# A change to a kernel

A Trainium2 kernel in raw Bass. Each change is traced through the code before it is run; then its result is given, and at the end why.

## The inputs

From the reference program:

~~~python
D_MODEL = 1024
BATCH = 1
SEQ = 1024
DEPTH = 1
DEC_BATCH = 8
DEC_SEQ = 4
PAST_LEN = 4096
PAGE_SIZE = 128
C_CONV = D_MODEL
CONV_WIDTH = 31
N_HEADS = 8
QK_NOPE = 128
QK_ROPE = 64
V_DIM = 128
Q_LORA = 384
KV_LORA = 256
ROPE_THETA = 10000.0
Q_BLOCK = 128
ATTN_SCALE = (QK_NOPE + QK_ROPE) ** -0.5
D_FF = 2816
FFN_CONV_WIDTH = 3
DN_ALPHA = (2.0 * DEPTH) ** 0.25
DN_BETA = (8.0 * DEPTH) ** -0.25
LN_EPS = 1e-5
RMS_EPS = 1e-6
SPLIT_Q = 2 * C_CONV
SPLIT_KV = SPLIT_Q + Q_LORA
SPLIT_KR = SPLIT_KV + KV_LORA
SPLIT_GATE = SPLIT_KR + QK_ROPE
IN_WIDTH = SPLIT_GATE + 2 * D_MODEL
POOL_NUM, POOL_DEN = 5, 4
kernel_name = 'hybrid_conformer_mla_convffn_deepnorm_step'
~~~

The reference program's inputs, by name, type and shape:

~~~text
x_prompt: float32 [1, 1024, 1024]
x_sample: float32 [8, 4, 1024]
cache_kv_latent: float32 [1, 320, 128, 256]
cache_k_rope: float32 [1, 320, 128, 64]
state_conv: float32 [1, 8, 30, 1024]
state_ffn_conv: float32 [1, 8, 2, 5632]
page_table: int32 [8, 32]
w_in: float32 [1, 1024, 4800]
b_in: float32 [1, 4800]
conv_dw_w: float32 [1, 31, 1024]
conv_dw_b: float32 [1, 1024]
conv_ln_g: float32 [1, 1024]
conv_ln_b: float32 [1, 1024]
w_conv_out: float32 [1, 1024, 1024]
q_norm_g: float32 [1, 384]
w_uq: float32 [1, 384, 1536]
kv_norm_g: float32 [1, 256]
w_uk: float32 [1, 256, 8, 128]
w_uv: float32 [1, 256, 8, 128]
w_mla_out: float32 [1, 1024, 1024]
w_mix_out: float32 [1, 1024, 1024]
ln1_g: float32 [1, 1024]
ln1_b: float32 [1, 1024]
w_up: float32 [1, 1024, 5632]
ffn_dw_w: float32 [1, 3, 5632]
ffn_dw_b: float32 [1, 5632]
w_down: float32 [1, 2816, 1024]
ln2_g: float32 [1, 1024]
ln2_b: float32 [1, 1024]
~~~

## The kernel

This version passes the check below. Parts that the changes do not touch are left out, as marked.

~~~python
from contextlib import ExitStack
import numpy as np
import concourse.bass as bass
from concourse import mybir
F32 = mybir.dt.float32
F32R = mybir.dt.float32r
BF16 = mybir.dt.bfloat16
I32 = mybir.dt.int32
ALU = mybir.AluOpType
ACT = mybir.ActivationFunctionType
AX = mybir.AxisListType
P = 128
D = 1024
S = 1024
NB, NT = 8, 4
NS = NB * NT
T = S + NS
CW = 31
FW = 3
H = 8
DN, DR, DV = 128, 64, 128
# ... lines 22 to 25 left out
SCALE = (DN + DR) ** -0.5
# ... lines 27 to 34 left out
CH = T // 3
# ... lines 36 to 44 left out
def program(nc, A, O):
    ctx = ExitStack()
    with ctx:
# ... lines 48 to 64 left out
        RAW, HL = 2, 4
        R0 = 4480
        wraw = at("wraw", [P, RAW, D], F32, R0)
        whi = at("whi", [P, HL, D], F32R, R0 + 8192)
        wlo = at("wlo", [P, HL, D], F32R, R0 + 24576)
# ... lines 70 to 72 left out
        N2 = N1C + MT
# ... lines 74 to 92 left out
        Z = R1 + 4 * XB
# ... lines 94 to 109 left out
        psx = [ctx.enter_context(nc.psum_tensor(f"ps{n}", [P, 3, 512], F32)) for n in "ab"]
# ... lines 111 to 131 left out
        cs = at("cs", [P, T], F32, X0 + 59136)
# ... lines 133 to 141 left out
        qrt = at("qrt", [P, T], F32, X0 + 8448)
        qrf = at("qrf", [P, T], F32, X0 + 63360)
        qrb = at("qrb", [P, T], F32, X0 + 25344)
# ... lines 145 to 153 left out
        qsr = at("qsr", [P, H, NS], F32, Z + 26112)
# ... lines 155 to 248 left out
        w_used = sem("w_used")
        free = [sem(f"acc_read_{n}") for n in "ab"]
# ... lines 251 to 276 left out
        proj_done = sem("q_projected")
        proj_hi = sem("head_hi_done")
        qr_t = sem("q_rope_terms")
        qr_lo = sem("q_rope_lo_done")
# ... lines 281 to 286 left out
        pt_lo = sem("prob_lo_done")
        pv_done = sem("pv_done")
        o_read = sem("pv_read")
# ... lines 290 to 374 left out
        U2 = list(uses)
# ... lines 376 to 405 left out
        def slot3(t, n):
            return t[:, n % t.shape[1], :].rearrange("p (k c) -> p k c", c=P)
        def split(x):
            return x.rearrange("p (c n) -> p c n", n=CH)
# ... lines 410 to 456 left out
        def _(sp):
            def load(n, src):
                sp.wait_ge(lo_done, n + 1)
                sp.dma_start(slot3(wraw, n % RAW), src).then_inc(raw_in[n % RAW], 16)
# ... lines 461 to 492 left out
            with sp.Fori(1, MT) as m:
# ... lines 494 to 498 left out
                sp.dma_start(wrow[:, :], A["w_mix_out"][0, bass.ds(m * P, P), :]).then_inc(wr_in, 16)
# ... lines 500 to 513 left out
            sp.wait_ge(w_used, N1C + HL)
# ... lines 515 to 521 left out
            sp.dma_start(cs[:, :], A["c_rope"]).then_inc(cs_in, 16)
# ... lines 523 to 531 left out
            with sp.Fori(0, H // 2) as i:
                for s in range(2):
                    h = 2 * i + s
                    sp.wait_ge(lo_done, 2 * h + (N2 + 1))
                    s0, s1_ = slot3(wraw, N2), wraw[:, (N2 + 1) % RAW, 0:4 * P].rearrange("p (k n) -> p k n", k=2)
                    sp.dma_start(s0[:, 0:3, :], uq[:, :, bass.ds(2 * i * HQ + s * HQ, DN)]).then_inc(raw_in[0], 16)
# ... lines 538 to 541 left out
                    sp.dma_start(s0[:, 6:8, :], uk[:, :, bass.ds(2 * i * DN + s * DN, DN)]).then_inc(hq_in, 16)
                    if s == 0:
                        sp.wait_ge(lo_done, 2 * h + (N2 + 2))
                        for k in range(2):
                            sp.dma_start(s1_[:, k, :], uv[:, k, bass.ds(2 * i * DV, 2 * DV)]).then_inc(raw_in[1], 16)
            sp.wait_ge(qr_t, 3 * H)
# ... lines 548 to 593 left out
            def ffn_load(g, kind):
# ... lines 595 to 601 left out
                else:
# ... lines 603 to 605 left out
                    sp.dma_start(slot3(wraw, ns), w_up_v[:, :, cols]).then_inc(raw_in[ns % RAW], 16)
# ... lines 607 to 640 left out
        def _(act):
            def hi(n):
                act.wait_ge(raw_in[n % RAW], 16 * (n // RAW + 1))
                act.wait_ge(w_used, n + 1)
                nc.scalar.activation(whi[:, n % HL, :], wraw[:, n % RAW, :], ACT.Copy).then_inc(hi_done, 1)
# ... lines 646 to 680 left out
            for m in range(MT):
                s = m % 2
                past = lambda t: 1 if m >= CSUM and t % 2 == 0 else 0
                for t in range(4):
                    act.wait_ge(raw_in[t % RAW], 32 * m + 16 * ((t + 2) // 2 + 1))
                    act.wait_ge(w_used, 4 * m + (t + 3))
                    nc.scalar.activation(whi[:, (t + 2) % HL, :], wraw[:, t % RAW, :], ACT.Copy
                                         ).then_inc(hi_done, 1)
                    act.wait_ge(w_used, 4 * m + (HL + t + 1))
# ... lines 690 to 730 left out
                if m == CSUM - 1:
                    act.wait_ge(cl_p, 1)
                    nc.scalar.activation(split(stat[:, :]), acc(0), ACT.Copy, scale=1.0 / (2 * P)).then_inc(free[0], 1)
            def read_z(name, k, j, v):
                hi(N1B + k + 2)
                q, n = ring[name]
                act.wait_ge(w_used, N1B + k + HL + 1)
# ... lines 738 to 742 left out
            def stat_read(name, k, dst, scale, eps=None):
                q, n = ring[name]
                act.wait_ge(stat_done, k)
                if eps is None:
                    nc.scalar.activation(split(dst), acc(q), ACT.Copy, scale=scale).then_inc(free[q], 1)
                else:
                    nc.scalar.activation(split(dst), acc(q), ACT.Sqrt, scale=scale, bias=eps).then_inc(free[q], 1)
# ... lines 750 to 796 left out
            def hi_head(h, s):
                act.wait_ge(raw_in[0], 16 * h + 16 * (N2 // RAW + 1))
                act.wait_ge(hq_in, 32 * h + (32 if s else 48))
                act.wait_ge(w_used, 2 * h + (N2 + 1))
                nc.scalar.activation(whi[:, (N2 + 2 * s) % HL, :], wraw[:, 0, :], ACT.Copy).then_inc(hi_done, 1 + s)
            def hi_head_v(h):
                act.wait_ge(raw_in[1], 16 * h + 16 * (N2 // RAW + 2))
                act.wait_ge(w_used, 2 * h + (N2 + 2))
                nc.scalar.activation(whi[:, (N2 + 1) % HL, 0:4 * P], wraw[:, 1, 0:4 * P], ACT.Copy).then_inc(hi_done, 1)
            def latent_rows(ts):
                for t in ts:
# ... lines 808 to 812 left out
                    nc.scalar.activation(orow[j][0:n, :], pst[0:n, j, 0:KL + DR], ACT.Copy).then_inc(orow_r, 1)
# ... lines 814 to 817 left out
            def latent_rows_of_samples():
                for k in range(2):
                    nc.scalar.activation(cnr[:, k * P:(k + 1) * P], pst[0:NS, k, 320:320 + P], ACT.Copy)
                nc.scalar.activation(kr8[:, :], pst[0:NS, 0, 448:448 + DR], ACT.Copy).then_inc(orow_r, 1)
# ... lines 822 to 840 left out
            nc.scalar.activation(kr2[0:DR, :], zbuf[0:DR, 2, :], ACT.Copy).then_inc(rms_h, 1)
            nc.scalar.activation(kr2[DR:P, :], zbuf[0:DR, 2, :], ACT.Copy).then_inc(rms_h, 1)
# ... lines 843 to 858 left out
            latent_rows_of_samples()
            nc.scalar.activation(cnT[:, :, :], zbuf[:, 0:2, S:], ACT.Copy)
            nc.scalar.activation(krT[0:DR, :], zbuf[0:DR, 2, S:], ACT.Copy).then_inc(orow_r, 1)
            def cum(i):
                return i if i < 4 else 4 + 2 * (i - 4)
            def act_project(h, s, piece):
                if piece == "rope":
                    act.wait_ge(orow_r, 10)
# ... lines 867 to 876 stand in the diff
                act.wait_ge(proj_done, 2 * h + 1)
                for to, p0, n in ((0, DR, DR), (DR, DR + 32, 32), (DR + 32, DR, 32)):
                    ins = nc.scalar.activation(split(qrb[to:to + n, :]), psx[0][p0:p0 + n, :, 0:CH], ACT.Copy, scale=SCALE)
                ins.then_inc(free[0], 2)
            def act_values(h, i2, r):
                act.wait_ge(pv_done, 4 * h + 1)
                if r < 3:
                    act.wait_ge(va_done, 3 * i2 + (r + 1))
                else:
                    act.wait_ge(w_used, 2 * h + (N2 + HL + 2))
                nc.scalar.activation(vh[:, 2 * r:2 * r + 2, :, :].rearrange("p k e n -> p (k e n)"), psx[r % 2][:, 2, :], ACT.Copy
                                     ).then_inc(proj_hi, 1)
            def act_exp_row(h, i):
                act.wait_ge(mx_done, 8 * h + (i + 1))
                act.wait_ge(t_done, 12 * h + (cum(i - 2) + 3 if i >= 3 else (1, 3, 1)[i]))
# ... lines 892 to 894 left out
            def act_prob(h, q):
                for g in range(cum(q + 1) - cum(q)):
                    nb = min(4, q + 1 - 4 * g)
                    act.wait_ge(t_done, 12 * h + (cum(q) + g + 4))
                    act.wait_ge(pv_done, 4 * h + (q // 2 + 1))
                    bank = (cum(q) + g) % 2
                    nc.scalar.activation(pth[:, 4 * g:4 * g + nb, (q % 2) * P:(q % 2 + 1) * P],
                                         pst[:, bank, 0:nb * P].rearrange("p (k n) -> p k n", n=P), ACT.Copy
                                         ).then_inc(pt_hi, 1)
            def act_out(h, a_):
                act.wait_ge(pv_done, 4 * h + (a_ + 2))
                nc.scalar.activation(vt[:, bass.ds(h, 1), a_ * 2 * P:(a_ + 1) * 2 * P].rearrange("p o n -> p (o n)"),
                                     psx[PVB[a_]][:, 2, 0:2 * P], ACT.Copy).then_inc(o_read, 1)
            def act_head(h, s, more, i2):
                for i in range(8):
                    act_exp_row(h, i)
                    if i >= 2:
                        act_prob(h, i - 2)
                    if i <= 3 and s == 0:
                        act_values(h, i2, i)
                    if i in (4, 6):
                        act_out(h, i // 2 - 2)
                    if i == 3 and more:
                        hi_head(h + 1, 1 - s)
                        if s:
# ... lines 920 to 934 stand in the diff
                                             psx[r // 2][:, r % 2, :], ACT.Copy).then_inc(ql_r, 1)
                act_out(h, 3)
            act.sem_inc(o_read, 2)
            q, n = ring["ya7"]
            act.wait_ge(free[q], n + 2)
            act_second_rope(0)
            for piece in ("rope", "query", "key"):
                act_project(0, 0, piece)
# ... lines 943 to 954 left out
            def act_exp(b):
                act.wait_ge(mf_done, 3 * b + 3)
                act.wait_ge(spt_done, b + 1)
                nc.scalar.activation(ex[:, 0:1024], pst[:, :, :].rearrange("p r n -> p (r n)"), ACT.Exp,
                                     bias=nmg[:, bass.ds(b, 1)],
                                     accum_out=lsg[:, 0, bass.ds(b, 1)])
                nc.scalar.activation(ex[:, 1024:], sn[:, :], ACT.Exp, bias=nmg[:, bass.ds(b, 1)],
                                     accum_out=lsg[:, 1, bass.ds(b, 1)]).then_inc(ex_done, 1)
# ... lines 963 to 1000 left out
            values_hi(range(MT - 1), slice(EARLY, S))
            act.wait_ge(cm_p, 3)
            nc.scalar.activation(olr[:, 0, :], psx[1][:, 0, 0:KL], ACT.Copy).then_inc(cm_a, 1)
            values_hi((MT - 1,), slice(EARLY, S))
# ... lines 1005 to 1010 left out
            nc.scalar.activation(vt[:, :, S:], pst[:, 0, 0:H * NS].rearrange("p (h n) -> p h n", h=H), ACT.Copy
                                 ).then_inc(vs_read, 1)
            act.wait_ge(vs_read, 1)
            nc.scalar.activation(vth[:, :, S:], vt[:, :, S:], ACT.Copy).then_inc(vh_done, 1)
# ... lines 1015 to 1065 left out
            def ffn_hi(g, kind):
# ... lines 1067 to 1077 left out
                act.wait_ge(w_used, n + 1)
                nc.scalar.activation(whi[:, ns % HL, :], wraw[:, ns % RAW, :], ACT.Copy).then_inc(hi_done, 1)
# ... lines 1080 to 1094 left out
            def act_ffn(g):
                for kind in kinds(g):
# ... lines 1097 to 1109 left out
                    act.wait_ge(w_used, n + (HL + 1))
                    nc.scalar.activation(split(ue[v][:, FW - 1:]), acc(v), ACT.Copy).then_inc(free[v], 1)
# ... lines 1112 to 1142 left out
        def _(pool):
            pool.sem_inc(lo_done, RAW)
            def lo(n):
                pool.wait_ge(hi_done, n + 1)
                nc.gpsimd.tensor_tensor(wlo[:, n % HL, :], wraw[:, n % RAW, :], whi[:, n % HL, :].bitcast(F32),
# ... lines 1148 to 1153 left out
            def centre(m):
# ... lines 1155 to 1157 left out
                if m:
                    pool.wait_ge(cl_g, CG[f"d{m}"])
                    first = u[:, 0, :] if m == 1 else s1[:, :]
                    step(f"p{m}", nc.gpsimd.tensor_tensor(s1[:, :], first, u[:, m, :], ALU.add))
            def add_squares(m):
                pool.wait_ge(cl_s, CS[f"sq{m}"])
                step(f"q{m}", nc.gpsimd.tensor_tensor(tmp[1][:, :], tmp[1][:, :], tmp[0][:, :], ALU.add))
            def x_tile(k):
# ... lines 1166 to 1168 left out
                nc.gpsimd.tensor_tensor(tmp[k % 2][:, :], xh[:, k, :].bitcast(F32), xl[:, k, :].bitcast(F32), ALU.add
# ... lines 1170 to 1172 left out
                if k:
                    first = tmp[0] if k == 1 else stat
                    nc.gpsimd.tensor_tensor(stat[:, :], first[:, :], tmp[k % 2][:, :], ALU.add).then_inc(x_sum, 1)
# ... lines 1176 to 1206 left out
            for n in range(N1C, N2):
                lo(n)
            with pool.Fori(0, H // 2) as i:
                for s in range(2):
                    for v, w in ((0, D), (1, 4 * P)):
                        if s and v:
                            continue
                        n = N2 + 2 * s + v
                        pool.wait_ge(hi_done, 4 * i + (n + 1))
                        nc.gpsimd.tensor_tensor(wlo[:, n % HL, 0:w], wraw[:, v, 0:w],
                                                whi[:, n % HL, 0:w].bitcast(F32), ALU.subtract).then_inc(lo_done, 1 + s)
            kv_rows = A["cache_kv_latent"].rearrange("l g (a r) c -> (l g a) (r c)", r=8)
            kr_rows = A["cache_k_rope"].rearrange("l g (a r) c -> (l g a) (r c)", r=8)
            def gather_rope(b, g):
                if b:
                    pool.wait_ge(ct_done, 8 * (b - 1) + 2 * g + 1)
                pool.indirect_dma_start(kb[:, 8 * g:8 * g + 8, :].rearrange("p t c -> p (t c)"), None, kr_rows,
                                        bass.IndirectOffsetOnAxis(ap=idx[:, b, g:g + 1], axis=0)).then_inc(k_in[g], 16)
            def gather_latent(b, g):
                if b >= 2:
                    pool.wait_ge(spv_done, 2 * (b - 2) + 1 + g // 2)
                pool.indirect_dma_start(cb[b % 2][:, 8 * g:8 * g + 8, :].rearrange("p t c -> p (t c)"), None, kv_rows,
# ... lines 1229 to 1235 stand in the diff
                gather_rope(0, g)
            pool.wait_ge(s_done, 8 * H)
            for g in range(3):
                gather_latent(0, g)
            pool.wait_ge(ql_t, 4)
            gather_latent(0, 3)
            for b in range(1, NB):
                for g in range(3):
# ... lines 1244 to 1259 left out
            def split_ahead(n, ns):
                pool.wait_ge(hi_done, n + 3)
                nc.gpsimd.tensor_tensor(wlo[:, (ns + 2) % HL, :], wraw[:, (ns + 2) % RAW, :],
                                        whi[:, (ns + 2) % HL, :].bitcast(F32), ALU.subtract).then_inc(lo_done, 1)
            def low(c):
                for k in (1, 3, 5, 7):
                    if k < 4:
# ... lines 1267 to 1269 left out
                        nc.gpsimd.tensor_scalar(res[:, k, part3(c)], res[:, k, part3(c)], vec[:, V_L1B + k:V_L1B + k + 1],
                                                None, ALU.add).then_inc(l1_g, 1)
# ... lines 1272 to 1274 left out
                    if c == 0 and k == 1:
                        pool.wait_ge(w_used, N5 + HL)
# ... lines 1277 to 1292 left out
            for i, t in enumerate(Y_TURN):
                if t not in Y_BY_VECTOR:
                    n, y = (P if t < 8 else NS), yrow[i % 4]
                    pool.wait_ge(y_n, i + 1)
                    nc.gpsimd.tensor_tensor(y[0:n, :], y[0:n, :], b2[0:n, :], ALU.add).then_inc(y_b, 1)
        @block.vector
        def _(dve):
# ... lines 1300 to 1312 left out
            with dve.Fori(0, MT // 2) as i:
                for s in range(2):
# ... lines 1315 to 1322 left out
                    link(nc.vector.tensor_copy(wtap[:, s, 0:CW],
                                               cwv[:, :].rearrange("p (k m) -> p m k", m=MT)[:, bass.ds(m, 1), :]
# ... lines 1325 to 1374 left out
            step("p", nc.vector.tensor_tensor(s1[:, :], s1[:, :], u[:, MT - 1, :], ALU.add))
            dve.wait_ge(cl_s, CS[f"sq{MT - 1}"])
            step("q", nc.vector.tensor_tensor(tmp[1][:, :], tmp[1][:, :], tmp[0][:, :], ALU.add))
            dve.wait_ge(cl_p, CP["t"] + 1)
            sums, squares_ = (pst[0:ST, 0, x:x + 3 * SUB] for x in (480, 480 + 3 * SUB))
            step("a", nc.vector.tensor_scalar(c_mean[0:ST, :], sums, 1.0 / D, None, ALU.mult))
            dve.wait_ge(cl_v, CV["a"])
            step("b", nc.vector.tensor_tensor(c_sq[0:ST, :], c_mean[0:ST, :], c_mean[0:ST, :], ALU.mult))
            dve.wait_ge(cl_v, CV["b"])
            step("v", nc.vector.scalar_tensor_tensor(out=c_var[0:ST, :], in0=squares_, scalar=1.0 / D, in1=c_sq[0:ST, :],
                                                     op0=ALU.mult, op1=ALU.subtract))
# ... lines 1386 to 1388 left out
            step("f", nc.vector.scalar_tensor_tensor(out=c_nmr[0:ST, :], in0=c_mean[0:ST, :], scalar=-1.0,
                                                     in1=c_rstd[0:ST, :], op0=ALU.mult, op1=ALU.mult))
            dve.wait_ge(cl_s, CS["br2"])
            for m in range(MT + 1):
                if m < MT:
                    step(f"u{m}", nc.vector.tensor_tensor(u[:, m, :], u[:, m, :], stat[:, :], ALU.mult))
                    dve.wait_ge(cl_v, CV[f"u{m}"])
                    step(f"n{m}", nc.vector.tensor_tensor(u[:, m, :], u[:, m, :], s1[:, :], ALU.add))
# ... lines 1397 to 1403 left out
            def merge_a(m):
                q, n = ring[f"ya{m}"]
                dve.wait_ge(w_used, N1C + m + HL + 1)
                dve.wait_ge(ga_in[m % 2], 16 * (m // 2 + 1))
                dve.wait_ge(ma_out[m % 2], 16 * (m // 2 + 1))
                nc.vector.tensor_tensor(split(stg[m % 2][:, :]), acc(q), split(gab[m % 2][:, :]), ALU.mult
# ... lines 1410 to 1412 left out
            for a, b in ((0, 1), (2, 3)):
                dve.wait_ge(rms_sq, b + 1)
                nc.vector.tensor_tensor(sqb[:, a, :], sqb[:, a, :], sqb[:, b, :], ALU.add).then_inc(rms_add, 1)
            dve.wait_ge(rms_sq, 5)
            dve.wait_ge(rms_add, 2)
            nc.vector.tensor_tensor(sqb[:, 2, :], sqb[:, 2, :], sqb[:, 4, :], ALU.add).then_inc(rms_add, 1)
# ... lines 1419 to 1425 left out
            for k in range(2):
                nc.vector.scalar_tensor_tensor(out=zbuf[:, k, :], in0=zbuf[:, k, :], scalar=vec[:, V_KG + k:V_KG + k + 1],
                                               in1=rk[:, :], op0=ALU.mult, op1=ALU.mult).then_inc(rms_n, 1)
            dve.wait_ge(cs_in, 16)
            nc.vector.tensor_tensor(qrt2[0:DR, :], zbuf[DR:P, 2, :], cs[DR:P, :], ALU.mult)
            nc.vector.tensor_tensor(zbuf[0:DR, 2, :], zbuf[0:DR, 2, :], cs[0:DR, :], ALU.mult).then_inc(rms_c, 1)
            dve.wait_ge(rms_c, 3)
            nc.vector.tensor_tensor(zbuf[0:DR, 2, :], zbuf[0:DR, 2, :], qrt2[0:DR, :], ALU.add).then_inc(rms_n, 1)
# ... lines 1434 to 1438 left out
            for k in range(3):
                nc.vector.scalar_tensor_tensor(out=zbuf[:, k + 3, :], in0=zbuf[:, k + 3, :],
                                               scalar=vec[:, V_QG + k:V_QG + k + 1], in1=rq[:, :], op0=ALU.mult,
                                               op1=ALU.mult).then_inc(rms_n, 1)
            merge_a(5)
            dve.wait_ge(rms_h, 4)
            nc.vector.tensor_tensor(krl[0:DR, :], zbuf[0:DR, 2, :], kr2[0:DR, :].bitcast(F32), ALU.subtract)
            nc.vector.tensor_tensor(krl[DR:P, :], zbuf[0:DR, 2, :], kr2[0:DR, :].bitcast(F32), ALU.subtract
                                    ).then_inc(rms_l, 1)
            merge_a(6)
            for k in range(3):
                dve.wait_ge(rms_h, k + 5)
                nc.vector.tensor_tensor(qnl[:, k, :], zbuf[:, k + 3, :], qnh[:, k, :].bitcast(F32), ALU.subtract
                                        ).then_inc(rms_l, 1)
# ... lines 1453 to 1491 stand in the diff
            def dve_values(h, r):
                dve.wait_ge(proj_hi, 5 * h + (4 + r))
                rows = slice(2 * r, 2 * r + 2)
                for e in range(2):
                    last = nc.vector.tensor_tensor(vl[e][:, rows, :],
                                                   psx[r % 2][:, 2, :].rearrange("p (k e n) -> p e k n", k=2, e=2)[:, e, :, :],
                                                   vh[:, rows, e, :].bitcast(F32), ALU.subtract)
                last.then_inc(v_lo, 1)
# ... lines 1500 to 1503 left out
            def dve_scale(h, q, s):
                dve.wait_ge(free[q % 2], 5 * h + (U2[1] + 3 + q // 2) if q % 2 else 6 * h + (U2[0] + 5 - s + q // 2))
# ... lines 1506 to 1508 left out
                nc.vector.tensor_scalar(pbuf[q % 3][:, 0:n], pbuf[q % 3][:, 0:n], rr[:, q:q + 1], None,
                                        ALU.mult).then_inc(p_done, 1)
            def dve_prob(h, q):
                for g in range(cum(q + 1) - cum(q)):
                    nb = min(4, q + 1 - 4 * g)
                    dve.wait_ge(pt_hi, 12 * h + (cum(q) + g + 1))
                    cols = slice((q % 2) * P, (q % 2 + 1) * P)
                    nc.vector.tensor_tensor(ptl[:, 4 * g:4 * g + nb, cols],
                                            pst[:, (cum(q) + g) % 2, 0:nb * P].rearrange("p (k n) -> p k n", n=P),
                                            pth[:, 4 * g:4 * g + nb, cols].bitcast(F32), ALU.subtract
# ... lines 1519 to 1524 stand in the diff
                    if 1 <= i <= 4 and s == 0:
                        dve_values(h, i - 1)
# ... lines 1527 to 1541 stand in the diff
            for piece in ("rope", "rope_lo", "query", "key"):
                dve_project(0, 0, piece)
            dve.wait_ge(smp_in, 16 * 3)
            for g in range(4):
                nc.vector.tensor_scalar(idx[:, :, g], ptb[:, :], 16.0, part[:, g:g + 1],
                                        ALU.mult, ALU.add).then_inc(idx_done, 1)
            with dve.Fori(0, H // 2 - 1) as i:
                for s in range(2):
# ... lines 1550 to 1554 left out
            nc.vector.tensor_copy(qall[:, 2, :, :].rearrange("p b (h t) -> p b h t", h=H),
                                  hbt(qsr[:, :, :].rearrange("p h n -> p (h n)"))).then_inc(ql_c, 1)
            for j in range(2):
                nc.vector.memset(qc[j][DR:P, 2, :], 0.0).then_inc(qc_done, 1)
                nc.vector.memset(qc[j][0:DR, 3, :], 0.0).then_inc(qc_done, 1)
            nc.vector.memset(krT[DR:P, :], 0.0).then_inc(qc_done, 1)
# ... lines 1561 to 1567 left out
            def queries(b, j):
                at_b = lambda x: x.rearrange("p o n -> p (o n)")
                nc.vector.tensor_copy(qc[j][:, 0:2, :], qall[:, 0:2, bass.ds(b, 1), :].rearrange("p k o n -> p k (o n)")
                                      ).then_inc(qc_done, 1)
                nc.vector.tensor_copy(qc[j][0:DR, 2, :], at_b(qall[0:DR, 2, bass.ds(b, 1), :])).then_inc(qc_done, 1)
                nc.vector.tensor_copy(qc[j][DR:P, 3, :], at_b(qall[DR:P, 2, bass.ds(b, 1), :])).then_inc(qc_done, 1)
# ... lines 1574 to 1579 left out
            def new_scores(b, first):
# ... lines 1581 to 1583 left out
                nc.vector.tensor_tensor(sn[0:HT, :], W[0:HT, 256:256 + NS],
                                        mnew[:, bass.ds(b, 1), :].rearrange("p o n -> p (o n)"), ALU.add).then_inc(nw_read, 1)
                dve.wait_ge(nw_read, b + 1)
                nc.vector.reduce_max(mxc[:, 1:2], sn[:, :], axis=AX.X).then_inc(mf_done, 1)
            def group_max(b):
# ... lines 1589 to 1591 left out
                nc.vector.reduce_max(nmg[:, bass.ds(b, 1)], mxc[:, :], axis=AX.X, negate=True).then_inc(mf_done, 1)
# ... lines 1593 to 1596 left out
            def out_copy(b):
                dve.wait_ge(spv_done, 2 * b + 2)
                nc.vector.tensor_copy(orw[:, bass.ds(b, 1), :].rearrange("p o n -> p (o n)"), W[:, 0:KL]).then_inc(or_done, 1)
# ... lines 1600 to 1628 left out
            nc.vector.tensor_tensor(ltg[:, :], lsg[:, 0, :], lsg[:, 1, :], ALU.add).then_inc(cm_v, 1)
# ... lines 1630 to 1645 left out
            nc.vector.tensor_tensor(ffb[:, :, :], efb[:, :, :], over_groups(rfb), ALU.mult).then_inc(cm_v, 1)
# ... lines 1647 to 1651 left out
            nc.vector.tensor_tensor(selb[:, :, :], sel[:, :].unsqueeze(1).to_broadcast([P, NB, HT]), over_q(fac[:, :]),
                                    ALU.mult).then_inc(cm_v, 1)
# ... lines 1654 to 1669 left out
            nc.vector.tensor_tensor(vtl[:, :, S:], vt[:, :, S:], vth[:, :, S:].bitcast(F32), ALU.subtract).then_inc(vl_done, 1)
# ... lines 1671 to 1675 left out
            for m in range(MT):
                dve.wait_ge(w_used, N3 + m + HL + 1)
# ... lines 1678 to 1684 left out
                nc.vector.tensor_tensor(mt[m % 2][:, :], mt[m % 2][:, :], stg[m % 2][:, :], ALU.add).then_inc(mg_done, 1)
# ... lines 1686 to 1699 left out
            for m in range(MT - 1):
                q = ring[f"mix{m}"][0]
                dve.wait_ge(w_used, N4 + m + HL + 1)
# ... lines 1703 to 1709 left out
            def last_mix(c):
# ... lines 1711 to 1716 left out
                else:
                    dve.wait_ge(w_used, N4 + m + HL + 1)
# ... lines 1719 to 1759 left out
            def scale_residual(ms):
                for m in ms:
                    if m % 2:
                        nc.vector.tensor_scalar(res[:, m, :], res[:, m, :], ALPHA, None, ALU.mult).then_inc(l1_a, 1)
                    else:
                        nc.vector.tensor_scalar(res[:, m, :], res[:, m, :], vec[:, V_L1B + m:V_L1B + m + 1], ALPHA,
                                                ALU.add, ALU.mult).then_inc(l1_a, 1)
            def ffn_conv(g, kind):
# ... lines 1768 to 1777 left out
                for part_ in range(2):
                    if part_:
                        dve.wait_ge(se_set, 2 * q + (2 if v else 1))
                    for k in range(FW):
                        h = h_s if part_ else h_p
                        src = se[v][:, :, k:k + NT] if part_ else ue[v][:, k:k + S]
                        if k == 0:
                            nc.vector.tensor_scalar(h, src, tap(0), bias, ALU.mult, ALU.add).then_inc(h_chain, 1)
                        else:
                            dve.wait_ge(h_chain, c0 + 3 * part_ + k)
                            nc.vector.scalar_tensor_tensor(out=h, in0=src, scalar=tap(k), in1=h, op0=ALU.mult,
                                                           op1=ALU.add).then_inc(h_chain, 1)
                        if v and g != "first" and part_ == 0 and k == 1:
                            down_add(g, DOWN0 if kind == VAL0 else DOWN1, 0)
            def ffn_mult(g, kind):
# ... lines 1793 to 1795 left out
                nc.vector.tensor_tensor(hb[1][:, :], hb[0][:, :], hb[1][:, :], ALU.mult).then_inc(f_done, 1)
# ... lines 1797 to 1802 left out
            def down_add(g, kind, mm):
# ... lines 1804 to 1808 left out
                else:
                    dve.wait_ge(w_used, n + (HL + 1))
                m = 4 * half_ + mm
                q = mm % 2
                nc.vector.tensor_tensor(split(res[:, m, :]), split(res[:, m, :]), acc(q), ALU.add).then_inc(free[q], 1)
# ... lines 1814 to 1873 left out
        def _(pe):
            def product(n, j, hi_x, lo_x, ks=KT, stop_inc=w_used, parts=None):
                wh, wl = slot3(whi, n), slot3(wlo, n)
# ... lines 1877 to 1886 left out
            def first_third(c, ks):
                wh, wl = slot3(whi, 0), slot3(wlo, 0)
# ... lines 1889 to 1911 left out
            pe.sem_inc(w_used, HL)
# ... lines 1913 to 1931 left out
            first_third(2, range(KT)).then_inc(w_used, 1)
# ... lines 1933 to 1968 left out
            for c in range(3):
                for m in range(2):
                    last = nc.tensor.matmul(psx[0][:, c, 0:CH], ones[:, :], u[:, m, c * CH:(c + 1) * CH],
# ... lines 1972 to 2004 left out
            wh, wl = slot3(whi, N1B + 3), slot3(wlo, N1B + 3)
            for k in range(KT):
                for w, x in ((wh, xh), (wh, xl), (wl, xh)):
                    for c in range(3):
                        last = nc.tensor.matmul(psx[j][:, c, 0:CH], w[:, k, :], x[:, k, c * CH:(c + 1) * CH],
                                                start=(k == 0 and x is xh and w is wh), stop=(k == KT - 1 and w is wl))
                if k in (2, 4, 6):
                    spread(k // 2 - 1)
            last.then_inc(w_used, 1)
# ... lines 2014 to 2026 left out
            def latent_rows(ts):
                for t in ts:
# ... lines 2029 to 2033 left out
                    last = nc.tensor.transpose(pst[:, j, KL:KL + DR], zbuf[0:DR, 2, cols], ident[0:DR, 0:DR])
                    if t >= 6:
                        last = nc.tensor.transpose(pst[0:NS, j, 320:320 + P], zbuf[:, j, S:], ident[:, :])
                    if t == 6:
                        last = nc.tensor.transpose(pst[0:NS, j, 448:448 + DR], zbuf[0:DR, 2, S:], ident[0:DR, 0:DR])
# ... lines 2039 to 2044 left out
            def cum(i):
                return i if i < 4 else 4 + 2 * (i - 4)
            def mm3(out, pairs, first=True, last=True):
                steps = [(w, x) for wh, wl, xh_, xl_ in pairs for w, x in ((wh, xh_), (wh, xl_), (wl, xh_))]
# ... lines 2049 to 2051 left out
            def project(q, wh, wl, k0, c):
                cols = slice(c * CH, (c + 1) * CH)
                return mm3(psx[q][:, c, 0:CH], [(wh[:, k0 + k, :], wl[:, k0 + k, :], qnh[:, k, cols], qnl[:, k, cols])
                                                for k in range(3)])
            def pe_rope(h, s):
                wh, wl = slot3(whi, N2 + 2 * s), slot3(wlo, N2 + 2 * s)
                pe.wait_ge(lo_done, 2 * h + (N2 + RAW + 1))
                pe.wait_ge(free[0], 6 * h + (U2[0] + 1))
# ... lines 2060 to 2085 stand in the diff
                    pe.wait_ge(lo_done, 2 * h + (N2 + RAW + 2))
                    pe.wait_ge(o_read, 4 * h + 2)
                elif r == 1:
                    pe.wait_ge(free[1], 5 * h + (U2[1] + 2))
                else:
                    pe.wait_ge(v_lo, 4 * i2 + (r - 1))
                for t in (2 * r, 2 * r + 1):
                    cols = slice(t * P, (t + 1) * P)
                    last = mm3(psx[r % 2][:, 2, (t % 2) * 2 * P:(t % 2 + 1) * 2 * P],
                               [(ckvh[:, k, cols], ckvl[:, k, cols], wh[:, k, :], wl[:, k, :]) for k in range(2)])
                last.then_inc(w_used if r == 3 else va_done, 1)
            def pe_scores(h, i, s):
                q = i % 2
                pe.wait_ge(free[q], 5 * h + (U2[1] + 2 + i // 2) if q else 6 * h + (U2[0] + 4 - s + i // 2))
                if i == 0:
                    pe.wait_ge(free[1], 5 * h + (U2[1] + 2))
                    pe.wait_ge(qr_lo, h + 1)
# ... lines 2103 to 2112 left out
                                                start=False, stop=True)
                last.then_inc(s_done, 1)
            def pe_prob(h, q):
                pe.wait_ge(p_done, 8 * h + (q + 1))
                for g in range(cum(q + 1) - cum(q)):
                    pe.wait_ge(pt_lo, 12 * h + (cum(q) + g + 1))
                    for k in range(4 * g, min(4 * g + 4, q + 1)):
                        last = nc.tensor.transpose(pst[:, (cum(q) + g) % 2, (k % 4) * P:(k % 4 + 1) * P],
# ... lines 2121 to 2127 stand in the diff
                else:
# ... lines 2129 to 2134 stand in the diff
                last.then_inc(pv_done, 1)
            def key_weights(rs):
                for r in rs:
                    for v in range(4):
                        h, k = 2 * r + v // 2, v % 2
                        last = nc.tensor.transpose(psx[r // 2][:, r % 2, v * P:(v + 1) * P], wukp[:, k, h * DN:(h + 1) * DN],
                                                   ident[:, :])
                    last.then_inc(ql_t, 1)
            def pe_head(h, s, more, i2, first=False):
                for i in range(8):
                    if i == 3 and s == 0:
                        pe_values(h, i2, 2)
                    pe_scores(h, i, s)
                    if i <= 1 and s == 0 and not first:
                        pe_values(h, i2, i)
                    if i >= 2:
                        pe_prob(h, i - 2)
                    if i == 3 and s == 0:
# ... lines 2153 to 2162 stand in the diff
                    key_weights((0, 1))
# ... lines 2164 to 2176 stand in the diff
            pe.sem_inc(pv_done, 1)
            pe_rope(0, 0)
            pe_query(0, 0)
            pe_key(0, 0)
            pe.wait_ge(orow_r, 9)
            for r in range(2):
                pe_values(0, 0, r)
            for h in range(2):
# ... lines 2185 to 2190 left out
            pe.wait_ge(pt_lo, 12 * H + 2)
            pe.wait_ge(ql_r, 4)
            pe.wait_ge(free[0], U2[0] + 6 * H + 1)
            pe.wait_ge(free[1], U2[1] + 5 * H + 1)
            pe.wait_ge(o_read, 4 * H + 2)
# ... lines 2196 to 2216 left out
            def turn(b, j, g, first, half):
# ... lines 2218 to 2224 left out
                elif g >= 2:
# ... lines 2226 to 2228 left out
                elif not first:
# ... lines 2230 to 2236 left out
                if g % 2 == 0:
# ... lines 2238 to 2240 left out
                    elif pair:
                        pe.wait_ge(ct_a, A_ALL * b + A_PAIR[pair - 1])
                    elif not first:
# ... lines 2244 to 2319 left out
            def mla_lo(cs_, ks):
                for k in ks:
                    pe.wait_ge(vl_done, max(MT // 2 + 1 if 2 in cs_ else 0, k + (1 if k < MT // 2 else 2)))
# ... lines 2323 to 2372 left out
            mla_lo((0, 1, 2), range(4, KT)).then_inc(w_used, 1)
# ... lines 2374 to 2388 left out
            def third(n, j, c, hi_x, lo_x, ks):
                wh, wl = slot3(whi, n), slot3(wlo, n)
# ... lines 2391 to 2409 left out
            for c in range(3):
# ... lines 2411 to 2416 left out
                else:
                    last.then_inc(w_used, 1)
            def first_up():
                blocks = [blk("first", kind) for kind in (GATE0, VAL0)]
                for c in range(3):
# ... lines 2422 to 2432 left out
                    for v, (n, ns) in enumerate(blocks):
# ... lines 2434 to 2441 left out
                        if c == 2:
                            last.then_inc(w_used, 1)
# ... lines 2444 to 2449 left out
            def down(g, kind):
                n, ns = blk(g, kind)
                wh, wl = (x[:, ns % HL, :].rearrange("p (k c) -> p k c", k=2) for x in (whi, wlo))
# ... lines 2453 to 2455 left out
                for mm in range(4):
# ... lines 2457 to 2467 left out
                    last.then_inc(dn_done if mm < 3 else w_used, 1)
# ... lines 2469 to 2493 left out
            def y_product(i, t, n, h):
                nb, ns = blk("last", DOWN1 if h else DOWN0)
                wh, wl = (x[:, ns % HL, :].rearrange("p (k c) -> p k c", k=2) for x in (whi, wlo))
# ... lines 2497 to 2527 left out
def constants():
# ... lines 2529 to 2532 left out
    rope = np.concatenate([cos, cos, -sin, sin], 0)
# ... lines 2534 to 2558 left out
~~~

## The check

Each version is built for the chip and then run in the instruction-level simulator with its race detector on. The run must end, and the outputs must be finite and agree with the reference within bounds. A version can fail by a data race, a semaphore race, a deadlock, NaN or inf, wrong values, a read of memory that it has not written, or a refusal by the build. The simulator fills memory that was never written with NaN and refuses most reads of bytes that still belong to an earlier tile. The race detector takes semaphore waits and drains, with what follows from them, as order. Queue order serves between TensorE's matmuls and transposes, except in the row-tile case below; on another engine it does not order a compute instruction's write after an earlier compute instruction's read, whatever the distance. It also counts as data races, when nothing orders them, two engines on one PSUM bank and 32-partition quadrant, reads included; two matmuls from different row tiles of one tiling mode into one bank and quadrant; and two Pool instructions in which different Q7 cores both read or both write the same 16 partitions, the cores being counted from each operand's start partition. A wait on an engine's compute instruction covers its earlier compute instructions. Most reads of SBUF or PSUM bytes last written under another tensor's name are refused, padding included.

## Change 1, to the kernel above

~~~diff
--- before.py
+++ after.py
@@ -867,10 +867,16 @@
                     act.wait_ge(qr_t, 3 * h + 3)
                     nc.scalar.activation(qr2[0:DR, :], qrf[0:DR, :], ACT.Copy).then_inc(proj_hi, 1)
                 elif piece == "query":
-                    act.wait_ge(proj_done, 2 * h + 2)
+                    if s:
+                        act.wait_ge(w_used, 2 * h + (N2 + HL + 1))
+                    else:
+                        act.wait_ge(proj_done, 2 * h + 2)
                     nc.scalar.activation(split(qh[:, :]), acc(1), ACT.Copy, scale=SCALE).then_inc(proj_hi, 1)
                 else:
-                    act.wait_ge(w_used, 2 * h + (N2 + HL + 1))
+                    if s:
+                        act.wait_ge(proj_done, 2 * h + 2)
+                    else:
+                        act.wait_ge(w_used, 2 * h + (N2 + HL + 1))
                     nc.scalar.activation(knh[:, :].rearrange("p (b n) -> p b n", b=2), psx[0][:, 0:2, :], ACT.Copy
                                          ).then_inc(proj_hi, 1)
             def act_second_rope(h):
@@ -920,15 +926,23 @@
                             hi_head_v(h + 1)
                 if more and s:
                     act_second_rope(h + 1)
-                act_out(h, 2)
-                act_prob(h, 6)
-                if more:
-                    act_project(h + 1, 1 - s, "rope")
-                    act_project(h + 1, 1 - s, "query")
-                act_prob(h, 7)
-                if more:
-                    act_project(h + 1, 1 - s, "key")
+                    act_out(h, 2)
+                    act_prob(h, 6)
+                    act_project(h + 1, 0, "rope")
+                    act_project(h + 1, 0, "query")
+                    act_prob(h, 7)
+                    act_project(h + 1, 0, "key")
+                elif more:
+                    act_project(h + 1, 1, "rope")
+                    act_project(h + 1, 1, "key")
+                    act_prob(h, 6)
+                    act_out(h, 2)
+                    act_prob(h, 7)
+                    act_project(h + 1, 1, "query")
                 else:
+                    act_out(h, 2)
+                    act_prob(h, 6)
+                    act_prob(h, 7)
                     for r in range(4):
                         act.wait_ge(ql_t, r + 1)
                         nc.scalar.activation(wukT[:, 2 * r:2 * r + 2, :, :].rearrange("p h k n -> p (h k n)"),
@@ -1229,7 +1243,7 @@
                                         bass.IndirectOffsetOnAxis(ap=idx[:, b, g:g + 1], axis=0)
                                         ).then_inc(c_in_q[b % 2][g], 16)
             pool.wait_ge(idx_done, 4)
-            pool.wait_ge(proj_done, 2 * H)
+            pool.wait_ge(w_used, N2 + HL + 2 * H)
             pool.wait_ge(orow_out[0], 32 * 5)
             pool.wait_ge(orow_out[1], 32 * 4)
             for g in range(4):
@@ -1453,39 +1467,46 @@
             merge_a(7)
             def cum(i):
                 return i if i < 4 else 4 + 2 * (i - 4)
+            def sample_rope(h):
+                for r in (0, DR):
+                    last = nc.vector.tensor_copy(qsr[r:r + DR, bass.ds(h, 1), :].rearrange("p o n -> p (o n)"),
+                                                 qrf[0:DR, S:])
+                last.then_inc(qr_t, 1)
+            def dve_second_rope(h, part_):
+                if part_ == 0:
+                    dve.wait_ge(free[0], 6 * h + (U2[0] - 3))
+                    nc.vector.tensor_tensor(qrf[0:DR, :], qrb[DR:P, :], cs[DR:P, :], ALU.mult)
+                    nc.vector.tensor_tensor(qrb[0:DR, :], qrb[0:DR, :], cs[0:DR, :], ALU.mult).then_inc(qr_t, 1)
+                else:
+                    dve.wait_ge(qr_t, 3 * h + 1)
+                    nc.vector.tensor_tensor(qrf[0:DR, :], qrf[0:DR, :], qrb[0:DR, :], ALU.add).then_inc(qr_t, 1)
+                    dve.wait_ge(qr_t, 3 * h + 2)
+                    sample_rope(h)
             def dve_project(h, s, piece):
                 if piece == "rope":
-                    if s == 0:
-                        dve.wait_ge(proj_done, 2 * h + 1)
-                        for to, p0, t0, n in ((0, 32, DR, 32), (32, 0, DR + 32, 32)):
-                            nc.vector.scalar_tensor_tensor(out=split(qrt[to:to + n, :]), in0=psx[0][p0:p0 + n, :, 0:CH],
-                                                           scalar=SCALE, in1=split(cs[t0:t0 + n, :]), op0=ALU.mult, op1=ALU.mult)
-                        nc.vector.scalar_tensor_tensor(out=split(qrf[0:DR, :]), in0=psx[0][0:DR, :, 0:CH], scalar=SCALE,
-                                                       in1=split(cs[0:DR, :]), op0=ALU.mult, op1=ALU.mult).then_inc(qr_t, 1)
-                    else:
-                        dve.wait_ge(free[0], 6 * h + (U2[0] - 3))
-                        nc.vector.tensor_tensor(qrt[0:DR, :], qrb[DR:P, :], cs[DR:P, :], ALU.mult)
-                        nc.vector.tensor_tensor(qrf[0:DR, :], qrb[0:DR, :], cs[0:DR, :], ALU.mult).then_inc(qr_t, 1)
+                    dve.wait_ge(proj_done, 2 * h + 1)
+                    for to, p0, t0, n in ((0, 32, DR, 32), (32, 0, DR + 32, 32)):
+                        nc.vector.scalar_tensor_tensor(out=split(qrt[to:to + n, :]), in0=psx[0][p0:p0 + n, :, 0:CH],
+                                                       scalar=SCALE, in1=split(cs[t0:t0 + n, :]), op0=ALU.mult, op1=ALU.mult)
+                    nc.vector.scalar_tensor_tensor(out=split(qrf[0:DR, :]), in0=psx[0][0:DR, :, 0:CH], scalar=SCALE,
+                                                   in1=split(cs[0:DR, :]), op0=ALU.mult, op1=ALU.mult).then_inc(qr_t, 1)
                     dve.wait_ge(qr_t, 3 * h + 1)
                     nc.vector.tensor_tensor(qrf[0:DR, :], qrf[0:DR, :], qrt[0:DR, :], ALU.add).then_inc(qr_t, 1)
                     dve.wait_ge(qr_t, 3 * h + 2)
-                    for r in (0, DR):
-                        last = nc.vector.tensor_copy(qsr[r:r + DR, bass.ds(h, 1), :].rearrange("p o n -> p (o n)"),
-                                                     qrf[0:DR, S:])
-                    last.then_inc(qr_t, 1)
+                    sample_rope(h)
                 elif piece == "rope_lo":
                     dve.wait_ge(proj_hi, 5 * h + 2 * s + 1)
                     nc.vector.tensor_tensor(qr2[DR:P, :], qrf[0:DR, :], qr2[0:DR, :].bitcast(F32), ALU.subtract
                                             ).then_inc(qr_lo, 1)
                 elif piece == "query":
-                    dve.wait_ge(proj_hi, 5 * h + 2 * s + 2)
+                    dve.wait_ge(proj_hi, 5 * h + 3 * s + 2)
                     nc.vector.tensor_scalar(qsn[:, bass.ds(h, 1), :].rearrange("p o n -> p (o n)"), psx[1][:, 2, CH - NS:CH],
                                             SCALE, None, ALU.mult)
                     nc.vector.scalar_tensor_tensor(out=split(ql[:, :]), in0=acc(1), scalar=SCALE,
                                                    in1=split(qh[:, :].bitcast(F32)), op0=ALU.mult, op1=ALU.subtract
                                                    ).then_inc(free[1], 1)
                 else:
-                    dve.wait_ge(proj_hi, 5 * h + 2 * s + 3)
+                    dve.wait_ge(proj_hi, 5 * h + s + 3)
                     nc.vector.tensor_tensor(knl[:, :].rearrange("p (b n) -> p b n", b=2), psx[0][:, 0:2, :],
                                             knh[:, :].bitcast(F32).rearrange("p (b n) -> p b n", b=2), ALU.subtract
                                             ).then_inc(free[0], 1)
@@ -1519,6 +1540,8 @@
                                             ).then_inc(pt_lo, 1)
             def dve_head(h, s, more, i2):
                 for i in range(8):
+                    if s == 0 and i <= 1:
+                        dve_second_rope(h + 1, i)
                     dve_max(h, i)
                     if i:
                         dve_scale(h, i - 1, s)
@@ -1527,15 +1550,22 @@
                     if i >= 2:
                         dve_prob(h, i - 2)
                 dve_scale(h, 7, s)
-                if more:
-                    dve_project(h + 1, 1 - s, "rope")
-                dve_prob(h, 6)
-                if more:
-                    dve_project(h + 1, 1 - s, "rope_lo")
-                    dve_project(h + 1, 1 - s, "query")
-                dve_prob(h, 7)
-                if more:
-                    dve_project(h + 1, 1 - s, "key")
+                if more and s:
+                    dve_project(h + 1, 0, "rope")
+                    dve_prob(h, 6)
+                    dve_project(h + 1, 0, "rope_lo")
+                    dve_project(h + 1, 0, "query")
+                    dve_prob(h, 7)
+                    dve_project(h + 1, 0, "key")
+                elif more:
+                    dve_project(h + 1, 1, "rope_lo")
+                    dve_project(h + 1, 1, "key")
+                    dve_prob(h, 6)
+                    dve_prob(h, 7)
+                    dve_project(h + 1, 1, "query")
+                else:
+                    dve_prob(h, 6)
+                    dve_prob(h, 7)
             dve.sem_inc(pt_lo, 2)
             dve.wait_ge(orow_r, 10)
             dve.wait_ge(orow_out[0], 32 * 5)
@@ -2060,26 +2090,28 @@
                 for c in range(3):
                     last = project(0, wh, wl, 3, c)
                 last.then_inc(proj_done, 1)
-            def pe_query(h, s, prev=None):
+            def pe_query(h, s, prev=None, cs_=range(3)):
+                wh, wl = slot3(whi, N2 + 2 * s), slot3(wlo, N2 + 2 * s)
+                if 0 in cs_:
+                    pe.wait_ge(free[1], 5 * h + (U2[1] + 1))
+                for c in cs_:
+                    if c == 2 and prev is not None:
+                        pe.wait_ge(o_read, 4 * prev + 5)
+                    last = project(1, wh, wl, 0, c)
+                if 2 in cs_:
+                    last.then_inc(w_used if s else proj_done, 1 + s)
+            def pe_key(h, s):
                 wh, wl = slot3(whi, N2 + 2 * s), slot3(wlo, N2 + 2 * s)
                 if s:
                     pe.wait_ge(lo_done, 2 * h + (N2 + RAW + 1))
-                pe.wait_ge(free[1], 5 * h + (U2[1] + 1))
-                for c in range(3):
-                    if c == 2 and prev is not None:
-                        pe.wait_ge(o_read, 4 * prev + 5)
-                    last = project(1, wh, wl, 0, c)
-                last.then_inc(proj_done, 1 + s)
-            def pe_key(h, s):
-                wh, wl = slot3(whi, N2 + 2 * s), slot3(wlo, N2 + 2 * s)
-                if s == 0:
+                else:
                     pe.wait_ge(qr_t, 3 * h + 1)
                 pe.wait_ge(free[0], 6 * h + (U2[0] + 3 - s))
                 for c in range(2):
                     cols = slice(c * 512, (c + 1) * 512)
                     last = mm3(psx[0][:, c, :], [(wh[:, 6 + k, :], wl[:, 6 + k, :], ckvh[:, k, cols], ckvl[:, k, cols])
                                                  for k in range(2)])
-                last.then_inc(w_used, 1 + s)
+                last.then_inc(proj_done if s else w_used, 1 + s)
             def pe_values(h, i2, r):
                 wh, wl = (x[:, (N2 + 1) % HL, 0:4 * P].rearrange("p (k n) -> p k n", k=2) for x in (whi, wlo))
                 if r == 0:
@@ -2121,7 +2153,7 @@
                                                    pbuf[q % 3][:, k * P:(k + 1) * P], ident[:, :])
                     last.then_inc(t_done, 1)
             def pe_out(h, s, i2, a_):
-                pe.wait_ge(pt_lo, 12 * h + (cum(2 * a_ + 2) + 2))
+                pe.wait_ge(pt_lo, 12 * h + (cum(2 * a_ + 2) + (2 if a_ < 2 else 1)))
                 if a_ < 2:
                     pe.wait_ge(v_lo, 4 * i2 + (3 + a_))
                     pe.wait_ge(o_read, 4 * h + 2)
@@ -2129,6 +2161,8 @@
                     pe.wait_ge(o_read, 4 * h + (4 if a_ == 2 else 3))
                 k_last = 2 * a_ + 1
                 for k in range(k_last + 1):
+                    if k == 4:
+                        pe.wait_ge(pt_lo, 12 * h + (cum(2 * a_ + 2) + 2))
                     c0 = P if k == k_last else 0
                     last = mm3(psx[PVB[a_]][:, 2, c0:2 * P], [(vh[:, k, s, :], vl[s][:, k, :], pth[:, k, c0:],
                                                                ptl[:, k, c0:])], first=k == 0, last=k == k_last)
@@ -2153,10 +2187,18 @@
                         pe_values(h, i2, 3)
                     if i in (4, 6):
                         pe_out(h, s, i2, i // 2 - 2)
+                if more and s == 0:
+                    pe_key(h + 1, 1)
+                    pe_prob(h, 6)
+                    pe_out(h, s, i2, 2)
+                    pe_query(h + 1, 1, h, (0, 1))
+                    pe_prob(h, 7)
+                    pe_query(h + 1, 1, h, (2,))
+                    pe_out(h, s, i2, 3)
+                    return
                 if more:
-                    if s:
-                        pe.wait_ge(o_read, 4 * h + 3)
-                        pe_rope(h + 1, 1 - s)
+                    pe.wait_ge(o_read, 4 * h + 3)
+                    pe_rope(h + 1, 0)
                 else:
                     pe.wait_ge(wuk_in, 16)
                     pe.wait_ge(free[0], 6 * H + (U2[0] + 1))
@@ -2164,13 +2206,13 @@
                 pe_out(h, s, i2, 2)
                 pe_prob(h, 6)
                 if more:
-                    pe_query(h + 1, 1 - s, h)
+                    pe_query(h + 1, 0, h)
                 else:
                     pe.wait_ge(free[1], 5 * H + (U2[1] + 1))
                     key_weights((2, 3))
                 pe_prob(h, 7)
                 if more:
-                    pe_key(h + 1, 1 - s)
+                    pe_key(h + 1, 0)
                 pe_out(h, s, i2, 3)
             pe.wait_ge(rms_l, 6)
             pe.sem_inc(t_done, 3)
~~~

### Trace

1. The hunks in order.
- ACT `act_project`: for s=1, query and key swap their waits on `proj_done` and `w_used`.
- ACT `act_head`: three tails; the s=0 tail runs rope, key, prob 6, out 2, prob 7, query.
- Pool: the gather gate becomes `w_used` at N2+HL+2H.
- DVE: `sample_rope` and `dve_second_rope` are added, touching `qrf`, `qrb`, `qsr`, `qr_t`; the `proj_hi` offsets change for s=1.
- DVE `dve_head`: the second rope moves to i=0 and i=1 of the even head; the tails are split.
- PE: `pe_query` takes thirds, `pe_key` takes the `lo_done` wait, and the increments swap for s=1.
- PE `pe_out`: the `pt_lo` wait is split at k=4.
- PE `pe_head`: new s=0 tail; the s=1 tail keeps rope, out 2, prob 6, query, prob 7, key, out 3.

2. `proj_done` and `w_used`. Even head: rope +1, query +1 on `proj_done`; key +1, values +1 on `w_used`. Odd head: key +2 on `proj_done`, query +2 on `w_used`. Both total 4 a pair. For h=1, ACT key waits for `proj_done` 4, which PE key gives (2+2). ACT query waits for `w_used` N2+HL+4, given by PE query (2+2). Can `hi_head` overwrite weights still in use? Head 3 waits for `w_used` 6+N2+1 = N2+7, against N2+HL+2 = N2+6 before head 1's query and N2+8 after it. The query is now the last reader, so this closes. Pool's N2+HL+16 is reached only with head 7's query, so the gather still follows the last projection.

3. `lo_done`. Head 1's key waits for N2+RAW+3; the increments 1, 1, 2 give N2+RAW+4. The key runs before both query parts on PE, so the query needs no wait of its own.

4. `proj_hi`. Even head: rope 1, query 2, key 3, then four values, 7. Odd head: rope 8, key 9, query 10. DVE with h=1, s=1 waits 5+2+1=8, key 5+1+3=9, query 5+3+2=10. All match. `dve_values` is untouched.

5. PSUM in the s=0 tail, h=0. `pe_key(1,1)` waits for `free[0]` 6+U2[0]+2 = U2[0]+8: start U2[0]+1, rope +2, key +1, four score reads +4, so U2[0]+8. It writes banks 0 and 1 of `psx[0]` only. The query waits for `free[1]` 5+U2[1]+1 and, for c=2, `o_read` 5; with the initial 2 that is three real outputs. `pe_out` waits show that output 2 reuses output 1's place and output 3 reuses output 0's. The `PVB` line itself is left out, but c=2 on `psx[1]` still follows the read of output 2, as before.

6. Does the new tail deadlock? PE key needs only free banks and `lo_done`. ACT rope needs `qr_t` 6, given by `sample_rope(1)` at i=1. ACT key follows PE key; DVE rope_lo and key follow ACT. PE prob 6 needs `p_done` 7, issued before them. Output 2 needs `pt_lo` from prob 5. ACT prob 6 waits for `pv_done` 4: initial 1 plus outputs 0, 1, 2, and PE issues prob 6 then output 2 with no need of ACT prob 6. ACT out 2 gives `o_read` 5 and releases c=2. Prob 7 on PE needs `pt_lo` 12, ten real groups, all of probs 0 to 6. No cycle appears.

7. `pe_out` split. For a_=2 the first wait is 8+1=9, less the initial 2 = seven groups, 0 to 6. Group 7 holds blocks 4 and 5 of q=5, first read at k=4, behind a wait of 10. For a_=3 the waits are 13 and 14: groups 0 to 10, then 11. Both close.

8. `knh`, `qr2`, `qh` are rewritten by ACT after `act_exp_row(h, 7)`, which waits for `mx_done` of row 7 and so for the scores. Safe.

9. `dve_second_rope(h + 1, 0)` at i=0. Its wait, h+1=1: `free[0]` ≥ 6+U2[0]-3 = U2[0]+3. This is exactly ACT's `ins.then_inc(free[0], 2)` after filling `qrb`. PE key cannot start before U2[0]+3, so DVE key's increment comes later and does not enter this count. `qrb` is ready.

10. It then writes `qrf[0:DR, :]`. Who reads the old `qrf` of head 0? `sample_rope(0)` (read and `qr_t` 3), then ACT `qr2[0:DR, :]` copy (`proj_hi` 1), then DVE rope_lo: `nc.vector.tensor_tensor(qr2[DR:P, :], qrf[0:DR, :], ...).then_inc(qr_lo, 1)`. The first two are covered by the `proj_hi` wait before rope_lo. Is rope_lo's own read covered before the new write?

11. DVE waits between the two, head 0: query waits for `proj_hi` 2 and key for `proj_hi` 3. ACT query hangs on `proj_done` 2, ACT key on `w_used` from PE key. PE key hangs on `qr_t` 1 and `free[0]` U2[0]+3; PE query hangs on `free[1]` U2[1]+1. None of these follows rope_lo; `qr_lo` is waited for only in `pe_scores` at i=0. `smp_in` is a DMA load. The `idx` operations wait for nothing further. Then `free[0]` ≥ U2[0]+3 is met by ACT. So the wait chain leaves the read open.

12. Does a later trip have more? Head 2 follows head 1: after rope_lo come query, `dve_prob(1, 7)` and key. `dve_prob(1, 7)` waits for `pt_hi`, hence `t_done`, hence PE prob 7, whose `pt_lo` wait of 12·1+12 less 2 is group 9, q=6. That `dve_prob(1, 6)` is issued before rope_lo. ACT prob 7 waits for `pv_done` of output 2, needing at most q=5 groups. Open again.

13. Could `dve_max(h, 0)` close it? It follows `s_done`, and scores wait for `qr_lo` h+1, but the new call stands before `dve_max`. In the old code the write sat in the tail after `dve_max` and was covered. Only i=1 is now behind it. Queue order does not serve: this is a VectorE write after an earlier VectorE read, which the check does not order. The Trainium skill's VectorE page likewise says its DRAIN between operations is a start gap, not a data-visibility fence. Lines 1550 to 1554 are left out; no printed line supplies the wait.

14. The rest of `dve_second_rope`: part 1 waits for `qr_t` 3h+1, then 3h+2, so its own chain holds. The next `qrb` fill by ACT comes after `qr_t` of the odd head. `cs` is replaced only after `qr_t` 3H.

15. Weighing: counts, banks and slots agree, and no cycle was found. The one fault is the write of `qrf` at i=0 against rope_lo's read of `qrf[0:DR]` by the same engine, with no semaphore between them, from the first head on and on every schedule. A data race report is the forecast; values would probably still come out right.

Verdict before the run: it fails with a data race (chance of passing: 14 in 100).

### Result

The version failed with a data race.

~~~text
RaceCondition: Single-core race (core 0)
WRITE(qrf_119) without proper synchronization with prior op READ(qrf_119) which is DVE instruction #639, but this WRITE is only synchronized with DVE instructions through #638.
Prior Instruction I-4152 : DVE TensorTensor wait:S[head_hi_done]>=1 out=[dt.float32r@qr2_117_set+67584:[[1056, 64], [1, 1056]]] in=[dt.float32@qrf_119_set:[[1056, 64], [1, 1056]], dt.float32@qr2_117_set:[[1056, 64], [1, 1056]]] op=AluOpType.subtract  update:S[q_rope_lo_done]++1
Current Instruction I-4177 : DVE TensorTensor wait:S[acc_read_a]>=R[DVE_tmp_4174] out=[dt.float32@qrf_119_set:[[1056, 64], [1, 1056]]] in=[dt.float32@qrb_120_set+67584:[[1056, 64], [1, 1056]], dt.float32@cs_108_set+67584:[[1056, 64], [1, 1056]]] op=AluOpType.mult 
~~~

## Trying a fix

Step 10, with 13 and 15, found this: prior I-4152 is rope_lo's `qrf` read (DVE #639), current I-4177 is `dve_second_rope`'s first write, synchronized only through #638. The repair must cover the read: a wait for `qr_lo` of the previous head, placed before that write.

~~~diff
--- before.py
+++ after.py
@@ -1475,4 +1475,5 @@
             def dve_second_rope(h, part_):
                 if part_ == 0:
+                    dve.wait_ge(qr_lo, h)
                     dve.wait_ge(free[0], 6 * h + (U2[0] - 3))
                     nc.vector.tensor_tensor(qrf[0:DR, :], qrb[DR:P, :], cs[DR:P, :], ALU.mult)
~~~

`dve_second_rope(h, 0)` runs after rope_lo of heads 0 to h-1, one increment each, so `qr_lo` reaches h exactly when the read of `qrf` is done. The increment stands earlier in the VectorE program, so no deadlock follows. Part 1 keeps its `qr_t` waits, and the rope of an even head follows scores that wait for `qr_lo`. The remaining risk is a fault hidden behind this first stop, perhaps in a left-out overlay, in the reordered tails. Chance of passing: 80 in 100.

The patched version passed the check.

The pass confirms that waiting for `qr_lo` h satisfies the check and builds without deadlock; the patched version was not run on a chip. The patch cures the fault and keeps the early second rope. The awaited rope_lo is the same engine's earlier instruction; the first products of `dve_second_rope` now wait for it to complete. Just before the call in `dve_head` would serve equally.

## Why change 1 failed

The deciding rule is the check's: outside TensorE, queue order does not order a compute instruction's write after an earlier compute instruction's read.

The old kernel wrote `qrf` in the tail. The loop's `dve_prob` waits had by then followed `pt_hi`, `t_done` and PE's scores, which wait for `qr_lo` h+1.

A chip would probably be unharmed (not run). The skill pages call VectorE strict FIFO and several DVE operations lie between the two, but this stays an inference, and the DRAIN warning there concerns read-after-write.

The trace in hindsight. Steps 10, 11 and 13 decided it.

Step 2 is false in "ACT query waits for `w_used` N2+HL+4": for h=1, 2h + (N2+HL+1) is N2+HL+3. PE query lifts the count from N2+HL+2 to N2+HL+4, so the wait is still met only by it.

Step 5 leaned on the unprinted `PVB`, steps 8 and 13 on the unprinted `dve_max`. The patched version's pass bears out the simulator side of steps 2 to 7: no deadlock and no further race reported. The trace named no second fault.

To carry over. When a write on an engine other than TensorE is moved ahead of waits that used to precede it, list the last reads of its destination, those by the same engine included, and find for each a semaphore wait or a drain that orders the write after that read, directly or through a chain.
